# A change to a kernel

A Trainium2 kernel in raw Bass. Each change is traced through the code before it is run; then its result is given, and at the end why.

## The inputs

From the reference program:

~~~python
D_MODEL = 1024
BATCH = 1
SEQ = 1024
DEPTH = 2
CHUNK = 64
Q_BLOCK = 128
HEAD_DIM = 64
ROT_DIM = HEAD_DIM // 4
ROPE_THETA = 500000.0
EPS = 1e-6
N_FOX_HEADS = 8
N_DSA_HEADS = 8
N_IDX_HEADS = 8
IDX_DIM = 64
TOPK_MAX = 256
FOX_W = N_FOX_HEADS * HEAD_DIM
DSA_W = N_DSA_HEADS * HEAD_DIM
EVEN_SIZES = (FOX_W, FOX_W, FOX_W, N_FOX_HEADS,
              DSA_W, HEAD_DIM, HEAD_DIM,
              N_IDX_HEADS * IDX_DIM, IDX_DIM, N_IDX_HEADS)
EVEN_IN = FOX_W * 3 + N_FOX_HEADS + DSA_W + 2 * HEAD_DIM + N_IDX_HEADS * IDX_DIM + IDX_DIM + N_IDX_HEADS
EVEN_MIX = FOX_W + DSA_W
N_SWA_HEADS = 16
N_SWA_KV = 2
WINDOW = 128
WINDOW_CHUNKS = WINDOW // CHUNK
ODD_SIZES = (N_SWA_HEADS * HEAD_DIM, N_SWA_KV * HEAD_DIM, N_SWA_KV * HEAD_DIM)
ODD_IN = N_SWA_HEADS * HEAD_DIM + 2 * N_SWA_KV * HEAD_DIM
ODD_MIX = N_SWA_HEADS * HEAD_DIM
D_FF = 2816
CONV_W = 3
N_EVEN = (DEPTH + 1) // 2
N_ODD = DEPTH // 2
kernel_name = 'hybrid_fox_dsa_swa_convffn'
F32 = jnp.float32
def setup_inputs(seed: int = 0) -> dict:
    key = jax.random.key(seed)
    ks = jax.random.split(key, 16)
    n = jax.random.normal
    x = n(ks[0], (BATCH, SEQ, D_MODEL), F32)
    positions = (jax.random.randint(ks[1], (BATCH, 1), 0, 4096)
                 + jnp.arange(SEQ)[None, :]).astype(jnp.int32)
    norm_gains = 1.0 + 0.05 * n(ks[2], (DEPTH, 4, D_MODEL), F32)
    even_w_in = n(ks[3], (N_EVEN, D_MODEL, EVEN_IN), F32) * D_MODEL ** -0.5
    even_b_forget = 3.0 + 0.5 * n(ks[4], (N_EVEN, N_FOX_HEADS), F32)
    even_w_out = n(ks[5], (N_EVEN, EVEN_MIX, D_MODEL), F32) * EVEN_MIX ** -0.5
    odd_w_qkv = n(ks[6], (N_ODD, D_MODEL, ODD_IN), F32) * D_MODEL ** -0.5
    odd_sinks = 0.5 * n(ks[7], (N_ODD, N_SWA_HEADS), F32)
    odd_w_out = n(ks[8], (N_ODD, ODD_MIX, D_MODEL), F32) * ODD_MIX ** -0.5
    ffn_w_in = n(ks[9], (DEPTH, D_MODEL, 2 * D_FF), F32) * D_MODEL ** -0.5
    ffn_conv_w = n(ks[10], (DEPTH, CONV_W, 2 * D_FF), F32) * CONV_W ** -0.5
    ffn_conv_b = 0.01 * n(ks[11], (DEPTH, 2 * D_FF), F32)
    ffn_w_out = n(ks[12], (DEPTH, D_FF, D_MODEL), F32) * D_FF ** -0.5
    return {'x': x, 'positions': positions, 'norm_gains': norm_gains,
            'even_w_in': even_w_in, 'even_b_forget': even_b_forget, 'even_w_out': even_w_out,
            'odd_w_qkv': odd_w_qkv, 'odd_sinks': odd_sinks, 'odd_w_out': odd_w_out,
            'ffn_w_in': ffn_w_in, 'ffn_conv_w': ffn_conv_w, 'ffn_conv_b': ffn_conv_b,
            'ffn_w_out': ffn_w_out}
def setup_inputs(seed=0):
    import zlib
    import numpy as np
    out = dict(_drawn_inputs(seed))
    spreads = {}
    factors = {'odd_sinks': 8.0, 'ffn_conv_b': 4.343}
    for name, (base, spread) in spreads.items():
        noise = np.random.default_rng([zlib.crc32(name.encode()), seed]).standard_normal(out[name].shape)
        drawn = base * np.exp(spread * noise) if base else spread * noise
        out[name] = __import__('jax').numpy.asarray(drawn.astype(out[name].dtype))
    for name, factor in factors.items():
        out[name] = (out[name] * factor).astype(out[name].dtype)
    return out
~~~

## The kernel

This version passes the check below. Parts that the changes do not touch are left out, as marked.

~~~python
from contextlib import ExitStack
from itertools import accumulate
import numpy as np
import concourse.bass as bass
from concourse import mybir
F32 = mybir.dt.float32
F32R = mybir.dt.float32r
BF16 = mybir.dt.bfloat16
I32 = mybir.dt.int32
U32 = mybir.dt.uint32
ALU = mybir.AluOpType
ACT = mybir.ActivationFunctionType
AX = mybir.AxisListType
P = 128
T = 1024
D = 1024
KT = D // P
TB = T // P
HALF = 512
HD = 64
CHUNK = 64
# ... lines 22 to 25 left out
NH = 8
# ... lines 27 to 32 left out
C_OQ, C_OK, C_OV = 0, 1024, 1152
K_ID, K_TRI, K_SWA, K_DSA1, K_CHUNK = 0, 128, 256, 512, 640
K_FREQ, K_EPS, K_ONE, K_NROW, K_BIT, K_END = 768, 769, 770, 771, 780, 812
def constants():
# ... lines 37 to 42 left out
    kk = np.arange(2 * P)[None, :] // CHUNK - 2
# ... lines 44 to 56 left out
class Stage:
    used = []
    def __init__(self, nc, name):
        self.nc, self.name, self.ctx = nc, name, ExitStack()
# ... lines 61 to 66 left out
    def ps(self, name, shape):
        return self.ctx.enter_context(self.nc.psum_tensor(f"{self.name}_{name}", shape, F32))
    def sem(self, name):
        Stage.used.append(self.nc.alloc_semaphore(f"{self.name}_{name}"))
        return Stage.used[-1]
# ... lines 72 to 76 left out
class Halves:
    def __init__(self, hi, lo):
        self.hi, self.lo = hi, lo
# ... lines 80 to 104 left out
def in_order(text):
    return [(w.rstrip("0123456789"), int(w[len(w.rstrip("0123456789")):])) for w in text.split()]
# ... lines 107 to 113 left out
class FrontWeights:
# ... lines 115 to 117 left out
    EARLY = 2
    def __init__(self, st, w):
        self.raw = [st.sb(f"raw{s}", [P, KT, P], side="right") for s in range(2)]
        self.w_hi, self.w_lo = st.sb("w_hi", [P, 4, KT, P], F32R, side="right"), st.sb("w_lo", [P, 4, KT, P], F32R, side="right")
        self.prod = [st.ps(f"prod{s}", [P, T]) for s in range(2)]
        self.w_in = [st.sem(f"w_in{s}") for s in range(2)]
        self.hi_done, self.lo_done, self.prod_done = st.sem("hi_done"), st.sem("lo_done"), st.sem("prod_done")
        self.turns_in = st.sem("turns_in")
        self.w = w.rearrange("(k p) c -> p k c", p=P)
# ... lines 127 to 146 left out
    def lo(self, pool, n):
        pool.wait_ge(self.hi_done, n + 1)
        for k in range(0, KT, 2):
            lo = pool.tensor_tensor(self.w_lo[:, n % 4, k:k + 2], self.raw[n % 2][:, k:k + 2], self.w_hi[:, n % 4, k:k + 2].bitcast(F32), ALU.subtract)
# ... lines 151 to 156 left out
def setup_stage(nc, block, g, x, positions, norm_gains, conv_w, conv_b, b_forget, consts, gain, act, fw):
    with Stage(nc, "setup") as st:
# ... lines 159 to 162 left out
        rows = st.sb("rows", [88, 4, P])
# ... lines 164 to 167 left out
        ps = [st.ps(f"ps{i}", [P, KT, P]) for i in range(2)]
# ... lines 169 to 260 left out
        def _(dve):
            steps = [0]
# ... lines 263 to 321 left out
def even_front_stage(nc, block, g, fw, act, fqk, dq, fv, kk, dv, iw, isc, packs, select, rounds, pre, heads):
    N_KEY, N_MISC, N_IQ, N_FQK, N_DQ, N_FV = fw.N_KEY, fw.N_MISC, fw.N_IQ, fw.N_FQK, fw.N_DQ, fw.N_FV
    ROPED = [N_KEY] + [N_IQ + i for i in range(4)] + [N_DQ + i for i in range(4)]
    BLOCKS = range(2, TB)
    NB = len(BLOCKS)
    steps = [(h, b) for h in range(NH) for b in BLOCKS]
# ... lines 328 to 344 left out
    with Stage(nc, "front") as st:
# ... lines 346 to 356 left out
        H = [slice(h * HALF, (h + 1) * HALF) for h in range(2)]
# ... lines 358 to 492 left out
        def _(pool):
# ... lines 494 to 536 left out
            for c in range(0, T, T // 4):
                w = slice(c, c + T // 4)
                lo = pool.tensor_tensor(pre.k_lo[1][own, w], heads[1][2][own, w], pre.k_hi[1][own, w].bitcast(F32), ALU.subtract)
# ... lines 540 to 703 left out
    pre.hi_done, pre.lo_done, pre.bias_in, pre.fv_done, pre.fv_taken = pre_hi, pre_lo, pre_bias, fv_done, fv_taken
FIRST_ROPED = 13
SIGNS_BY_TILE = (0, 2, 4, 6, 8, 10, 12, 14, 16, 18, 20)
EARLY_ROUNDS = 26
KB = 1024
class OddFront:
    N_KEY, N_Q, N_V, N_ALL = 0, 1, 9, 10
    ROPED = list(range(9))
    COLUMN = [C_OK] + [C_OQ + P * i for i in range(8)] + [C_OV]
    PAIRS, ROWS = 4, 8
# ... lines 714 to 718 left out
    EARLY = 2
    def __init__(self, nc, g, st, base, act, new_act, w, sinks, early, w_mix, mix_rows, x_src, x_mid, gains, ps, stats, x_in, x_out, gain_in,
                 sq1, iv1, sq2, iv2, mixed, summed, h_ready):
        self.nc, self.g, self.act, self.new_act = nc, g, act, new_act
        self.w, self.sinks, self.w_mix, self.mix_rows = w, sinks, w_mix, mix_rows
        self.x_src, self.x_mid, self.gains, self.ps = x_src, x_mid, gains, ps
# ... lines 725 to 727 left out
        def at(nm, shape, dt, offset):
            return nc.alloc_sbuf_tensor_at(f"odd_{nm}", shape, dt, offset=offset)
        K = base
        self.mhi = [at(f"mhi{k}", [P, D], F32R, K + 4 * KB * k) for k in range(KT)]
        self.mraw = [at(f"mraw{k}", [P, D], F32, K + 32 * KB + 4 * KB * k) for k in range(KT)]
        self.mlo = [at(f"mlo{k}", [P, D], F32R, K + 32 * KB + 4 * KB * k) for k in range(KT)]
        W = K + 64 * KB
        self.raw = [at(f"raw{i}", [P, KT, P], F32, W + 4 * KB * (2 + i)) for i in range(2)]
# ... lines 736 to 758 left out
        rows = [self.ROWS, self.PAIRS]
# ... lines 760 to 769 left out
        self.w_in, self.sink_in = [st.sem(f"w_in{s}") for s in range(2)], st.sem("sink_in")
# ... lines 771 to 780 left out
        self.o_turned, self.o_hi_done, self.o_lo_done = st.sem("o_turned"), st.sem("o_hi_done"), st.sem("o_lo_done")
# ... lines 782 to 794 left out
    def where(self, n):
# ... lines 796 to 821 left out
    def sync(self, sp, load_up):
# ... lines 823 to 849 left out
        rows = self.x_src.rearrange("(b p) d -> b p d", p=P)
# ... lines 851 to 979 left out
    def gpsimd(self, pool):
# ... lines 981 to 988 left out
        for k in range(1, KT, 2):
            pool.wait_ge(self.m_hi, k + 1)
            for c in range(0, D, D // 4):
                w = slice(c, c + D // 4)
                lo = pool.tensor_tensor(self.mlo[k][:, w], self.mraw[k][:, w], self.mhi[k][:, w].bitcast(F32), ALU.subtract)
# ... lines 994 to 1013 left out
    def tensor(self, pe):
        N_KEY, N_V, N_Q, N_ALL, NG = self.N_KEY, self.N_V, self.N_Q, self.N_ALL, self.NG
        act, ident = self.act, self.g.const[:, K_ID:K_ID + P]
        H = [slice(h * HALF, (h + 1) * HALF) for h in range(2)]
# ... lines 1018 to 1256 left out
class Selection:
    ROUNDS = 31
    ORDER = (7, 2, 6, 3, 5, 4)
    BLOCKS = range(2, TB)
    BY_SIGN = (7, 6, 5)
    BY_COUNT = (4, 2, 3)
    def __init__(self, st, g, isc):
        nb = TB - 2
        self.g, self.isc, self.nb, self.n = g, isc, nb, 0
        self.rank = self.eq = None
        self.junk = [st.sb(f"junk{i}", [P, w], BF16, side="right") for i, w in enumerate((T, WIDTH[4]))]
        self.cnt, self.need, self.sgn, self.ok = (st.sb(x, [P, nb], side="right") for x in ("cnt", "need", "sgn", "ok"))
        self.need_early, self.minus = (st.sb(x, [P, nb], side="right") for x in ("need_early", "minus"))
        self.cand, self.upd = (st.sb(x, [P, nb], U32, side="right") for x in ("cand", "upd"))
        self.done, self.minus_ready, self.signed = st.sem("select_step"), st.sem("minus_ready"), st.sem("signed")
# ... lines 1272 to 1427 left out
class EarlyHeads:
    def __init__(self, nc, k_at, q_at, bias_at):
        def at(nm, shape, dt, offset):
            return nc.alloc_sbuf_tensor_at(f"pre_{nm}", shape, dt, offset=offset)
        self.k_hi = [at(f"k_hi{i}", [P, T], F32R, k_at + 4 * KB * i) for i in range(2)]
        self.k_lo = [at(f"k_lo{i}", [P, T], F32R, k_at + 4 * KB * (2 + i)) for i in range(2)]
        self.q = [at(f"q{i}", [P, T], F32R, q_at + 4 * KB * i) for i in range(2)]
        self.negc = [at(f"negc{i}", [P, T], F32, bias_at + 4 * KB * i) for i in range(2)]
# ... lines 1436 to 1442 stand in the diff
    last = [j - 1 for j in first[1:]] + [NPARTS - 1]
    RING, TURNS, AHEAD, EXP_AHEAD, NP, ROWS, GRP = 4, 2, 6, 4, 6, 8, 4
    BEHIND, PT = 2, 4
    HEADS = len(heads)
    FOX_PARTS = first[TB * NH]
    KEYS_AFTER = 4
    fox = lambda n: steps[n]["h"] < NH
    by_dve = [not fox(n) and c > 0 for n, c, e in parts]
    dve_upto = [sum(by_dve[:j + 1]) for j in range(NPARTS)]
    with Stage(nc, "mix") as st:
# ... lines 1453 to 1461 left out
        assert nc.sbuf_base <= pre.bias_at
        k_lo.append(nc.alloc_sbuf_tensor_at("mix_k_lo2", [P, T], F32R, offset=spare[0]))
        select.rank, select.eq = (nc.alloc_sbuf_tensor_at(f"mix_{x}", [P, T], F32, offset=at) for x, at in zip(("rank", "eq"), spare[1:]))
        S_ready, S_taken, exp_done, T_ready = (st.sem(x) for x in ("S_ready", "S_taken", "exp_done", "T_ready"))
        copied_act, copied_dve, summed, rs_ready, O_taken = (st.sem(x) for x in ("copied_act", "copied_dve", "summed", "rs_ready", "O_taken"))
        hi_packed, lo_packed, key_hi, key_lo, k_hi_packed, k_lo_packed = (
# ... lines 1468 to 1473 stand in the diff
        work = [0] + list(accumulate(select.chore_work(i, rounds) for i in range(chores)))
        due = [sum(w * spare_time[-1] < work[-1] * t for w in work[:-1]) for t in spare_time]
# ... lines 1476 to 1483 left out
        def pack_head_hi(act, h, what):
            x, r, k = heads[h]
            own, other = halves(r)
            if what == "own":
                act.wait_ge(S_ready, last[TB * (h - 1) - 1] + 1)
                act.activation(k_hi[h % 2][own, :], k[own, :], ACT.Copy).then_inc(k_hi_packed, 1)
            elif what == "other":
                act.activation(k_hi[h % 2][other, :], k[own, :], ACT.Copy).then_inc(k_hi_packed, 1)
# ... lines 1492 to 1494 left out
        def pack_sparse_keys(act, r):
            act.activation(k_hi[2][HD * r:HD * r + HD, :], dsa_keys, ACT.Copy).then_inc(key_hi, 1)
        def pack_head_lo(engine, h):
# ... lines 1498 to 1500 left out
            if h < NH:
                engine.wait_ge(k_hi_packed, 2 * (h - 2) + 1)
                own, other = halves(r)
                for i, to in enumerate((own, other)):
                    for c in range(0, T, T // 4):
                        w = slice(c, c + T // 4)
                        lo = engine.tensor_tensor(k_lo[h % 2][to, w], k[own, w], k_hi[h % 2][own, w].bitcast(F32), ALU.subtract)
# ... lines 1508 to 1528 left out
        def _(sp):
            sp.wait_ge(pre.fv_done, TB)
            for h in range(1, NH):
# ... lines 1532 to 1537 stand in the diff
            pool.wait_ge(pre.lo_done, 5)
            pool.wait_ge(first_other, 1)
            for c in range(0, T, T // 4):
                w = slice(c, c + T // 4)
                lo = pool.tensor_tensor(k_lo[1][other, w], heads[1][2][own, w], k_hi[1][own, w].bitcast(F32), ALU.subtract)
            lo.then_inc(first_other, 1)
            for h in range(2, HEADS):
                pack_head_lo(pool, h)
                if h == KEYS_AFTER:
                    pool.wait_ge(key_hi, 2)
                    for r in range(2):
                        pool.tensor_tensor(k_lo[2][HD * r:HD * r + HD, :], dsa_keys, k_hi[2][HD:P, :].bitcast(F32), ALU.subtract).then_inc(key_lo, 1)
            pool.wait_ge(lo_packed, HEADS - 2)
        @block.tensor
        def _(pe):
            def scores(j):
                n, c, e = parts[j]
                h, b, ks = steps[n]["h"], steps[n]["b"], key_slot(steps[n]["h"])
                if j == first[TB * h] and h < 2:
                    pe.wait_ge(pre.hi_done, h + 6)
                    pe.wait_ge(pre.lo_done, h + 4)
# ... lines 1559 to 1564 left out
                if j >= RING:
                    pe.wait_ge(S_taken, j - RING + 1)
# ... lines 1567 to 1591 left out
            pe.wait_ge(pre.fv_taken, TB)
# ... lines 1593 to 1599 left out
            pe.wait_ge(S_taken, NPARTS)
# ... lines 1601 to 1605 left out
        def _(act):
            def exp(n):
                nk = steps[n]["nk"]
                act.wait_ge(S_taken, last[n] + 1)
                act.activation(prob[:, n % NP, 0:nk], prob[:, n % NP, 0:nk], ACT.Exp,
                               bias=low[:, n % ROWS, last[n] - first[n]:last[n] - first[n] + 1], scale=-1.0).then_inc(exp_done, 1)
            def copy(j):
# ... lines 1613 to 1616 left out
                act.activation(pT[:, j % PT, 0:e - c], TR[j % TURNS][:, 0:e - c], ACT.Copy).then_inc(copied_act, 1)
            done = 0
            for j in range(NPARTS):
# ... lines 1620 to 1625 stand in the diff
                        pack_sparse_keys(act, h)
                    else:
                        pack_head_hi(act, h, what)
# ... lines 1629 to 1634 left out
        def _(dve):
            def bias_max(j):
# ... lines 1637 to 1641 left out
                if fox(n) and n % TB == 0 and n:
                    dve.wait_ge(negc_in[steps[n]["h"] % 2], 16 * ((steps[n]["h"] + 1) // 2))
                if i:
                    dve.wait_ge(S_taken, j)
                elif TB * NH + 2 <= n < TB * NH + TB:
                    select.settle(dve)
                dve.tensor_tensor_reduce(prob[:, n % NP, c:e], S[j % RING][:, 0:e - c], bias(n, c, e), -0.125,
                                         low[:, n % ROWS, i - 1:i] if i else BIG, ALU.add, ALU.min,
                                         low[:, n % ROWS, i:i + 1]).then_inc(S_taken, 1)
# ... lines 1651 to 1656 left out
            def normalise(grp):
# ... lines 1658 to 1661 left out
                dve.reciprocal(inv, sums[:, :, HD:HD + 1]).then_inc(rs_ready, 1)
                dve.wait_ge(rs_ready, grp + 1)
                dve.tensor_tensor(x["o"][:, x["b"]:x["b"] + GRP, x["col"]:x["col"] + HD], sums[:, :, 0:HD],
                                  inv.to_broadcast([P, GRP, HD]), ALU.mult).then_inc(O_taken, 1)
            dve.wait_ge(pre.bias_in, 16)
            groups = chore = 0
# ... lines 1668 to 1673 stand in the diff
                if 0 <= j - AHEAD < NPARTS and by_dve[j - AHEAD]:
                    copy(j - AHEAD)
                while groups < N // GRP and last[groups * GRP + GRP - 1] + AHEAD + BEHIND <= j:
# ... lines 1677 to 1688 stand in the diff
    NP = 7 * NS
    A11, S2, S1, S3, A12, S4, A22 = range(7)
    DT = FT // 2
# ... lines 1692 to 1700 stand in the diff
        t = nc.alloc_sbuf_tensor_at(f"{name}_{nm}", shape, dt, offset=offset)
        size = int(np.prod(shape[1:])) * (2 if dt == BF16 else 4)
        ends[0] = max(ends[0], offset + size)
        return t
    if odd_mixer:
        G, SMALL, RING, Y, RAW = base, base + 90 * KB, base + 90 * KB + 512, base + 114 * KB + 512, base + 122 * KB + 512
        odd_input, act = act, act_halves(nc, "odd_act", base + 130 * KB + 512)
    else:
        RING, RAW, Y, G = base, base + 24 * KB, base + 32 * KB, base + 40 * KB
        SMALL = base + 128 * KB
# ... lines 1711 to 1724 left out
    w_slots = [G + 56 * KB, G + 60 * KB] + [RING + 8 * KB * (c % 3) + 4 * KB * i for c in range(NT_UP - 3, NT_UP) for i in range(2)]
    NW, NB = len(w_slots), 8
    s_hi = [at(f"s_hi{i}", [P, QUARTER, P], F32R, a) for i, a in enumerate(w_slots)]
    s_lo = [at(f"s_lo{i}", [P, QUARTER, P], F32R, a + 2 * KB) for i, a in enumerate(w_slots)]
    w_sum = [at(f"w_sum{i}", [P, QUARTER, P], F32, G + 64 * KB + 2 * KB * i) for i in range(2)]
    up = {x: at(f"up_{x}", [P, T], F32, G + 68 * KB + 4 * KB * i) for i, x in enumerate("gv")}
    merged = at("merged", [P, HALF], F32, G + 76 * KB)
# ... lines 1732 to 1739 stand in the diff
            self.x = [at(f"x{i}{nm}", [P, D], F32, ring + 4 * KB * i) for i in range(2)]
            self.junk = at(f"junk{nm}", [P, D], BF16, ring + 8 * KB)
            self.h = [at(f"h{i}{nm}", [P, D], F32, th + 4 * KB * i) for i in range(2)]
    R = HALF_OF
    n_mid = Norm("m", G + 64 * KB, G + 72 * KB, Y)
    n_out = Norm("o", G + 22 * KB, G + 30 * KB, RAW)
    last_x = None if onward else at("x_last", [P, D], F32, RING + 4 * KB)
# ... lines 1747 to 1754 left out
    NR = 4
    raw_ring = [at(f"draw{i}", [P, HALF], F32, RAW + 2 * KB * i) for i in range(NR)]
    a11, a21, a22, a12 = quarters = [at(f"a{x}", [P, DT, HALF], F32, G + 22 * KB * i) for i, x in enumerate(("11", "21", "22", "12"))]
    s4_lo, s4_hi = (at(f"s4_{x}", [P, DT, HALF], F32R, G + a * KB) for a, x in ((0, "lo"), (44, "hi")))
    wt = at("wt", [P, DT, HALF], F32, R)
    c2 = at("c2", [P, TB // 2, D], F32, R + 32 * KB)
    c11 = at("c11", [P, TB // 2, HALF], F32, Y)
    raw_up = [at(f"raw{i}", [P, KT, P], F32, RAW + 4 * KB * i) for i in range(2)]
    raw_pair[1] = dict(zip("gv", raw_up))
# ... lines 1764 to 1770 stand in the diff
    wo = w_out[layer]
    off = {"g": 0, "v": FT}
    tapw = lambda x, t, i: g.conv[:, (layer * 3 + t) * 2 * FT + off[x] + i:(layer * 3 + t) * 2 * FT + off[x] + i + 1]
    biasw = lambda x, i: g.conv[:, 6 * 2 * FT + layer * 2 * FT + off[x] + i:6 * 2 * FT + layer * 2 * FT + off[x] + i + 1]
    rows_of = lambda t: t.rearrange("(b p) d -> b p d", p=P)
    ident = g.const[:, K_ID:K_ID + P]
    with Stage(nc, name) as st:
        st.sb("arena", [P, (194 * KB + 512 if odd_mixer else 129 * KB) // 4])
        raw_in = [st.sem(f"raw_in{i}") for i in range(2 if odd_mixer else 4)]
        gain_in = [st.sem(f"gain_in{i}") for i in range(2)]
        x_in, x_out = [st.sem(f"x_in{i}") for i in range(2)], [st.sem(f"x_out{i}") for i in range(2)]
        if not odd_mixer:
            mhi_done, mlo_done, rt1, rt2 = st.sem("mhi_done"), st.sem("mlo_done"), st.sem("rt1"), st.sem("rt2")
            o_turned, o_hi, o_lo = st.sem("o_turned"), st.sem("o_hi"), st.sem("o_lo")
# ... lines 1785 to 1801 left out
        row_in, wt_in = [st.sem(f"row_in{i}") for i in range(NR)], [st.sem(f"wt_in{i}") for i in range(4)]
# ... lines 1803 to 1807 left out
        tail_in, tail_out = (None, None) if onward else (st.sem("tail_in"), st.sem("tail_out"))
        out_sq1, out_rt1, out_iv1, out_mixed, out_summed = (st.sem(f"out_{x}") for x in ("sq1", "rt1", "iv1", "mixed", "summed"))
        out_gained = st.sem("out_gained")
        out_sq2, out_rt2, out_iv2, out_h, out_turned, out_hi, out_lo = (st.sem(f"out_{x}") for x in ("sq2", "rt2", "iv2", "h", "turned", "hi", "lo"))
# ... lines 1812 to 1818 stand in the diff
        MIXES = 0 if odd else TB
        if ahead:
            next_in, next_hi, next_lo = [st.sem(f"next_in{i}") for i in range(2)], st.sem("next_hi"), st.sem("next_lo")
            next_raw = [at(f"next_raw{i}", [P, KT, P], F32, unit(2 + i)) for i in range(2)]
            next_w = [[at(f"next_{part}{i}", [P, KT, P], F32R, unit(u + j)) for i, u in enumerate((0, 4))] for j, part in enumerate(("hi", "lo"))]
# ... lines 1824 to 1848 left out
        def wait_row(eng, q):
            eng.wait_ge(row_in[q % NR], 16 * (q // NR + 1))
# ... lines 1851 to 1853 left out
        def wait_quarter(eng, i):
            sems, u = (gated_in, NEAR.index(i)) if i < 2 * DT else (far_in, i - 2 * DT)
# ... lines 1856 to 1864 left out
        for q in range(-1, steps_of(P3)):
            early = {P7: "t3", P6: "t2", P4: "t4", P5: "t1"}.get((q + 1) // DT)
# ... lines 1867 to 1887 left out
        def weight_of(r, q):
            raw = raw_pair[raw_set(r)]
            return {A11: raw["g"][:, 0:QUARTER, :], A12: raw["g"][:, QUARTER:KT, :], S4: raw["g"][:, QUARTER:KT, :],
                    S3: raw["v"][:, 0:QUARTER, :], A22: raw["v"][:, QUARTER:KT, :], S1: w_sum[0][:], S2: w_sum[1][:]}[q]
        with nc.Block() as block:
            @block.sync
            def _(sp):
# ... lines 1895 to 1898 left out
                def load_x(n):
# ... lines 1900 to 1905 left out
                    src = rows_of(x_src if n < TB else x_mid)[n % TB]
                    sp.dma_start((n_mid if n < TB else n_out).x[n % 2][:], src).then_inc(x_in[n % 2], 16)
                def load_up(u):
                    if u >= 2:
                        sp.wait_ge(up_lo, u - 1)
# ... lines 1911 to 1917 stand in the diff
                    if r >= 2:
                        sp.wait_ge(s_lo_done, 7 * (r - 1))
                    elif raw_set(r) == 0:
                        wait_act(sp)
                    for j, x in enumerate("gv"):
# ... lines 1923 to 1929 left out
                def load_row(q):
# ... lines 1931 to 1937 left out
                    sp.dma_start(raw_ring[q % NR][:], wo[r * P:(r + 1) * P, c]).then_inc(row_in[q % NR], 16)
                def load_wt(j):
# ... lines 1940 to 1943 left out
                    sp.dma_start(wt[:, j, :], wo[(DT + j) * P:(DT + j + 1) * P, H[1]]).then_inc(wt_in[j % 4], 16)
                def load_quarter(i):
# ... lines 1946 to 1956 left out
                    sems, u = (gated_in, NEAR.index(i)) if x < 2 else (far_in, i - 2 * DT)
                    if u >= 4:
# ... lines 1959 to 1970 stand in the diff
                    load_gains(0, n_mid, gains[0], gains[1])
                    load_up(0)
# ... lines 1973 to 2025 left out
                if not onward:
                    sp.wait_ge(step_done, steps_of(P3))
                    sp.dma_start(last_x[:], rows_of(x_mid)[TB - 1]).then_inc(tail_in, 16)
# ... lines 2029 to 2035 left out
            def _(sc):
                def first(n, src):
# ... lines 2038 to 2040 left out
                    sc.activation(std1[:, n:n + 1], ss1[:, n:n + 1], ACT.Sqrt, bias=g.const[:, K_EPS:K_EPS + 1],
                                  scale=1.0 / D).then_inc(rt1, 1)
                def store_x(n):
                    sc.wait_ge(summed, n + 1)
                    sc.dma_start(rows_of(x_mid)[n], n_mid.x[n % 2][:]).then_inc(x_out[n % 2], 16)
                def second(n):
# ... lines 2047 to 2049 left out
                    sc.activation(std2[:, n:n + 1], ss2[:, n:n + 1], ACT.Sqrt, bias=g.const[:, K_EPS:K_EPS + 1],
                                  scale=1.0 / D).then_inc(rt2, 1)
                def split_h(n, src):
# ... lines 2053 to 2059 stand in the diff
                def step_hi(q):
                    p, j = divmod(q, DT)
                    if p < P3:
# ... lines 2063 to 2075 left out
                        sc.activation(a_slot(q)[0], a_source(q), ACT.Copy).then_inc(a_hi, 1)
# ... lines 2077 to 2090 left out
                    sc.activation(b_slot(q)[0], b_source(q), ACT.Copy).then_inc(b_hi, 1)
                    if p in (P5, P2) and (q - steps_of(P5)) % 2 == 0:
# ... lines 2093 to 2095 left out
                        sc.activation(s4_hi[:, n, :], a11[:, n, :], ACT.Copy).then_inc(s4_hi_done, 1)
                def keep(p, b):
                    sc.wait_ge(step_done, steps_of(p + 1))
                    dst, kept = {P1: (c11[:, b, :], p1_kept), P7: (c2[:, b, H[1]], p7_kept), P6: (c2[:, b, H[0]], u2_kept)}[p]
                    sc.activation(dst, out_bank(p, b), ACT.Copy).then_inc(kept, 1)
                def part_square(b):
                    sc.wait_ge(o11_done, b + 1)
                    sc.activation(n_out.junk[:, H[0]], c11[:, b, :], ACT.Square, accum_out=ss1[:, b:b + 1]).then_inc(part_sq, 1)
                    sc.wait_ge(part_sq, b + 1)
                def out_first(b):
# ... lines 2106 to 2116 left out
                    sc.activation(n_out.junk[:] if b < TB // 2 else n_out.junk[:, H[0]], src, ACT.Square, accum_out=ss1[:, n:n + 1]).then_inc(out_sq1, 1)
                    sc.wait_ge(out_sq1, b + 1)
                    sc.activation(std1[:, n:n + 1], ss1[:, n:n + 1], ACT.Sqrt, bias=shift, scale=1.0 / D).then_inc(out_rt1, 1)
                def out_second(b):
                    n = TB + b
                    if b == TB - 1 and not onward:
                        for i, h in enumerate(H):
                            sc.wait_ge(out_summed, TB + i)
                            sc.dma_start(rows_of(x_dst)[b][:, h], last_x[:, h]).then_inc(tail_out, 16)
                        return
                    sc.wait_ge(out_summed, b + 1)
                    sc.dma_start(rows_of(x_dst)[b], n_out.x[n % 2][:]).then_inc(x_out[n % 2], 16)
# ... lines 2129 to 2132 left out
                    sc.activation(std2[:, n:n + 1], ss2[:, n:n + 1], ACT.Sqrt, bias=g.const[:, K_EPS:K_EPS + 1],
                                  scale=1.0 / D).then_inc(out_rt2, 1)
                def out_split(b):
                    if not onward:
                        return
                    for i in range(2 * b, 2 * b + 2):
                        sc.wait_ge(out_turned, i + 1)
                        k = 4 * (i % 2)
                        sc.activation(act.block(act.hi, b)[:, k:k + 4, :], turn_bank(i).rearrange("p (k c) -> p k c", k=4), ACT.Copy).then_inc(out_hi, 1)
                def mix_and_norms():
                    for what, i in FIRST_STEPS:
                        if what == "heads":
# ... lines 2145 to 2152 stand in the diff
                        if b in (2, 3):
                            split_h(b - 2, ps[2 + b % 2])
                        first(b, ps[b % 2])
                        if b >= 3:
                            split_h(b - 1, ps[2 + (b - 1) % 2])
# ... lines 2158 to 2178 left out
                def token_sums_hi(k):
                    for j, i in enumerate((1, 3, 2)):
                        sc.wait_ge(t_sum, 4 * k + j + 1)
                        sc.activation(t_hi[i][:, k, :], t_raw[i][:, k, :], ACT.Copy).then_inc(t_hi_done, 1)
                def hi(m):
# ... lines 2184 to 2193 left out
                    sc.activation(s_hi[m % NW][:], weight_of(r, q), ACT.Copy).then_inc(s_hi_done, 1)
                def first_product(r):
# ... lines 2196 to 2198 left out
                    sc.activation(up["g"][:, H[0]], bank(7 * r + A11), ACT.Copy).then_inc(first_done, 1)
# ... lines 2200 to 2224 left out
                sc.activation(t_hi[4], t4_sum[:], ACT.Copy).then_inc(t4_hi_done, 1)
# ... lines 2226 to 2253 left out
                for what, b in LAST_STEPS:
# ... lines 2255 to 2264 left out
                    elif what == "next" and ahead:
                        sc.wait_ge(next_in[b], 16)
                        sc.wait_ge(step_done, steps_of(P3) + WHOLE)
                        sc.activation(next_w[0][b][:], next_raw[b][:], ACT.Copy).then_inc(next_hi, 1)
# ... lines 2269 to 2273 left out
            def _(pool):
# ... lines 2275 to 2306 left out
                for i in range(2 if ahead else 0):
                    pool.wait_ge(next_hi, i + 1)
                    for k in range(0, KT, 2):
                        lo = pool.tensor_tensor(next_w[1][i][:, k:k + 2], next_raw[i][:, k:k + 2], next_w[0][i][:, k:k + 2].bitcast(F32), ALU.subtract)
                    lo.then_inc(next_lo, 1)
            @block.tensor
            def _(pe):
# ... lines 2314 to 2395 left out
                def turn_heads(b):
                    if b >= 2:
                        pe.wait_ge(o_lo, b - 1)
                    for k in range(HALF // P if b < 2 else 0, KT):
                        part, c = heads[k * P // HALF], k * P % HALF
                        mm = pe.transpose(heads_bank(b)[:, k, :], part[:, b, c:c + P], ident)
# ... lines 2402 to 2421 stand in the diff
                        pe.wait_ge(o_lo, b + 1)
                        pe.wait_ge(mixed, b - 1)
                        mix_block(b, range(KT)).then_inc(mix_ready, 1)
                        if b == 2:
                            pe.wait_ge(o_lo, TB)
                            turn(0, ps[2])
# ... lines 2428 to 2494 left out
            def _(dve):
# ... lines 2496 to 2559 left out
                def weight_sums(r):
                    if r >= NS:
                        return
                    raw = raw_pair[raw_set(r)]
# ... lines 2564 to 2643 left out
                def out21(b):
                    dve.wait_ge(u2_kept, b + 1)
                    dve.wait_ge(step_done, steps_of(P4 + 1))
                    dve.tensor_tensor(c2[:, b, H[0]], c2[:, b, H[0]], out_bank(P4, b), ALU.add).then_inc(o21_done, 1)
                def out22(b):
                    dve.wait_ge(p7_kept, b + 1)
                    dve.wait_ge(step_done, steps_of(P5 + 1))
                    dve.tensor_tensor(c2[:, b, H[1]], c2[:, b, H[1]], out_bank(P5, b), ALU.add).then_inc(o22_done, 1)
                def part_bias():
                    dve.wait_ge(part_sq, TB // 2)
                    dve.tensor_scalar(std1[:, 0:TB // 2], ss1[:, 0:TB // 2], 1.0 / D, EPS, ALU.mult, ALU.add).then_inc(part_ready, 1)
# ... lines 2655 to 2659 left out
                def out_mix(b):
                    n, later = TB + b, b - TB // 2
                    if b == 0:
                        dve.wait_ge(gain_in[1], 32 if onward else 16)
# ... lines 2664 to 2672 left out
                    dve.tensor_tensor(out_h_of(b)[:, H[0]], c11[:, later, :], n_out.g1[:, H[0]], ALU.mult).then_inc(out_gained, 1)
                    dve.wait_ge(out_sq1, b + 1)
                    dve.tensor_tensor(out_h_of(b)[:, H[1]], out_bank(P3, later), n_out.g1[:, H[1]], ALU.mult).then_inc(out_mixed, 1)
# ... lines 2676 to 2711 left out
                def mix_and_norms():
                    for what, i in FIRST_STEPS:
                        if what == "heads":
# ... lines 2715 to 2724 stand in the diff
                        mix(b, ps[b % 2])
                        add(b)
                        if b >= 3:
                            split_h(b - 1, ps[2 + (b - 1) % 2])
                        scale(b)
                    split_h(TB - 1, ps[2 + (TB - 1) % 2])
                def lo_part(u):
                    dve.wait_ge(whi_done, u + 1)
                    dve.tensor_tensor(wlo[u % 3][:], raw_up[u % 2][:], whi[u % 3][:].bitcast(F32), ALU.subtract).then_inc(up_lo, 1)
# ... lines 2734 to 2799 left out
def build(nc, x, positions, norm_gains, even_w_in, even_b_forget, even_w_out, odd_w_qkv, odd_sinks, odd_w_out,
# ... lines 2801 to 2805 left out
    with Stage(nc, "main") as st:
# ... lines 2807 to 2814 left out
        x_mid = nc.dram_tensor("x_mid", [T, D], F32).ap()
        x_odd = nc.dram_tensor("x_odd", [T, D], F32).ap()
# ... lines 2817 to 2819 left out
            return Halves(*([scope.sb(f"{p}{h}", [P, KT, HALF], F32R, side=side) for h in range(2)] for p in ("hi", "lo")))
        o = Stage(nc, "o")
        bias = Stage(nc, "sel")
        isc = bias.sb("isc", [P, PACK[-1] + WIDTH[-1]], side="right")
        select = Selection(bias, g, isc)
# ... lines 2825 to 2830 stand in the diff
            setup_stage(nc, block, g, x, positions, norm_gains, ffn_conv_w, ffn_conv_b, even_b_forget, consts, row(0, 0), act, fw)
            with Stage(nc, "even") as ev:
                fv_at = -(-nc.sbuf_base // 32) * 32
                fv = ev.sb("fv", [P, TB, NH, VW])
                fqk_at = -(-nc.sbuf_base // 32) * 32
                fqk = ev.sb("fqk", [P, 8, T])
                dq = ev.sb("dq", [P, 4, T])
                kk = ev.sb("kk", [P, T])
# ... lines 2839 to 2843 left out
                early = EARLY_ROUNDS
                heads = [(fqk[:, h // 2, :], h % 2, fqk[:, 4 + h // 2, :]) for h in range(NH)]
                heads += [(dq[:, h // 2, :], h % 2, None) for h in range(NH)]
                pre = EarlyHeads(nc, act_at + 48 * KB, act_at - 8 * KB, act_at + 16 * KB)
# ... lines 2848 to 2851 left out
                ps = [trunk_ps.ps(f"ps{i}", [P, T]) for i in range(4)]
                o_dsa, o_fox = (o.sb(x, [P, TB, D // 2], side="right") for x in ("o_dsa", "o_fox"))
                dsa_bias = lambda b: (const[:, K_CHUNK:K_CHUNK + P] if b == 0 else const[:, K_DSA1:K_DSA1 + 2 * P] if b == 1
                                      else isc[:, packed(b)])
                steps = [dict(h=h, b=b, nk=(b + 1) * P, col=h * HD, o=o_fox, v=lambda kt, h=h: fv[:, kt, h, :])
# ... lines 2857 to 2863 stand in the diff
            o.__exit__(None, None, None)
# ... lines 2865 to 2871 stand in the diff
        trunk_ps.__exit__(None, None, None)
_INS = ['x', 'positions', 'norm_gains', 'even_w_in', 'even_b_forget', 'even_w_out', 'odd_w_qkv', 'odd_sinks',
# ... lines 2874 to 2884 left out
~~~

## The check

Each version is built for the chip and then run in the instruction-level simulator with its race detector on. The run must end, and the outputs must be finite and agree with the reference within bounds. A version can fail by a data race, a semaphore race, a deadlock, NaN or inf, wrong values, a read of memory that it has not written, or a refusal by the build. The simulator fills memory that was never written with NaN and refuses most reads of bytes that still belong to an earlier tile.

## Change 1, to the kernel above

~~~diff
--- before.py
+++ after.py
@@ -1436,7 +1436,20 @@
         self.mask_id, self.mask = (at(x, [P, P], F32R, bias_at + 8 * KB + 4 * P * i) for i, x in enumerate(("mask_id", "mask")))
         self.q_at, self.q_end = q_at, q_at + 8 * KB
         self.bias_at = bias_at
-def causal_stage(nc, block, g, ps, heads, dsa_keys, spare, steps, select, rounds, pre):
+class MixRows:
+    EARLY = 3
+    HI_SLOT = (3, 4, 5, 0, 2, 10, 14, 12)
+    LO_SLOT = (6, 7, 8, 1, 9, 11, 15, 13)
+    HI_AFTER_TURN = {5: 3, 6: 3, 7: 7}
+    LO_AFTER_TURN = {4: 1, 5: 5, 6: 5, 7: 8}
+    def __init__(self, nc, where, w_mix):
+        def at(nm, dt, slot):
+            return nc.alloc_sbuf_tensor_at(f"mixrow_{nm}", [P, D], dt, offset=where + 4 * KB * slot)
+        self.where, self.w = where, w_mix
+        self.hi = [at(f"hi{k}", F32R, a) for k, a in enumerate(self.HI_SLOT)]
+        self.lo = [at(f"lo{k}", F32R, a) for k, a in enumerate(self.LO_SLOT)]
+        self.raw = [at(f"raw{k}", F32, a) for k, a in enumerate(self.LO_SLOT[:self.EARLY])]
+def causal_stage(nc, block, g, ps, heads, dsa_keys, spare, steps, select, rounds, pre, rows):
     parts = [(n, c, min(x["nk"], c + HALF)) for n, x in enumerate(steps) for c in range(0, x["nk"], HALF)]
     N, NPARTS = len(steps), len(parts)
     first = [next(j for j, p in enumerate(parts) if p[0] == n) for n in range(N)]
@@ -1468,6 +1481,9 @@
             st.sem(x) for x in ("hi_packed", "lo_packed", "key_hi", "key_lo", "k_hi_packed", "k_lo_packed"))
         negc_in = [st.sem(f"negc_in{s}") for s in range(2)]
         first_other = st.sem("first_other")
+        row_in, row_hi, row_lo = (st.sem(x) for x in ("row_in", "row_hi", "row_lo"))
+        ROW_HI_AT = {NPARTS - 26 + 4 * k: k for k in range(rows.EARLY)}
+        ROW_LO_AT = {NPARTS - 24 + 4 * k: k for k in range(rows.EARLY)}
         chores = select.late_chores(rounds)
         CHORE_PARTS = first[TB * NH + TB - 1]
         spare_time = list(accumulate(4 * (e - c) + 20 if j >= AHEAD + BEHIND else 0 for j, (n, c, e) in enumerate(parts[:CHORE_PARTS])))
@@ -1532,6 +1548,9 @@
                 if h >= 2:
                     sp.wait_ge(S_taken, last[TB * (h - 1) - 1] + 1)
                 sp.dma_start(negc[h % 2][:], g.negc_dram[h:h + 1, :].partition_broadcast(P)).then_inc(negc_in[h % 2], 16)
+            sp.wait_ge(S_taken, FOX_PARTS)
+            for k in range(rows.EARLY):
+                sp.dma_start(rows.raw[k][:], rows.w[k * P:(k + 1) * P, :]).then_inc(row_in, 16)
         @block.gpsimd
         def _(pool):
             own, other = halves(1)
@@ -1620,6 +1639,9 @@
                 if j == 2:
                     own, other = halves(1)
                     act.activation(k_hi[1][other, :], heads[1][2][own, :], ACT.Copy).then_inc(first_other, 1)
+                if j in ROW_HI_AT:
+                    act.wait_ge(row_in, 16 * rows.EARLY)
+                    act.activation(rows.hi[ROW_HI_AT[j]][:], rows.raw[ROW_HI_AT[j]][:], ACT.Copy).then_inc(row_hi, 1)
                 if j in packing:
                     h, what = packing[j]
                     if what == "sparse":
@@ -1668,6 +1690,10 @@
             for j in range(NPARTS + AHEAD + BEHIND + 1):
                 if j < NPARTS:
                     bias_max(j)
+                if j in ROW_LO_AT:
+                    k = ROW_LO_AT[j]
+                    dve.wait_ge(row_hi, k + 1)
+                    dve.tensor_tensor(rows.lo[k][:], rows.raw[k][:], rows.hi[k][:].bitcast(F32), ALU.subtract).then_inc(row_lo, 1)
                 while j < CHORE_PARTS and chore < due[j]:
                     select.late_chore(dve, chore, rounds)
                     chore += 1
@@ -1677,12 +1703,13 @@
                     normalise(groups)
                     groups += 1
             dve.wait_ge(O_taken, N // GRP)
+            dve.wait_ge(row_lo, rows.EARLY)
 def act_halves(nc, name, offset):
     act = Halves(*([nc.alloc_sbuf_tensor_at(f"{name}_{p}{h}", [P, KT, HALF], F32R, offset=offset + 32 * KB * h + 16 * KB * i)
                     for h in range(2)] for i, p in enumerate(("hi", "lo"))))
     act.offset = offset
     return act
-def trunk_stage(nc, g, name, layer, act, w_mix, mix_rows, w_in, w_out, gains, x_src, x_mid, x_dst, onward, ps, odd_mixer=None, ahead=None, heads=None):
+def trunk_stage(nc, g, name, layer, act, w_mix, mix_rows, w_in, w_out, gains, x_src, x_mid, x_dst, onward, ps, odd_mixer=None, ahead=None, heads=None, rows=None):
     PLAIN = 3
     NT_UP = 2 * PLAIN
     NS = FT - PLAIN
@@ -1692,9 +1719,8 @@
     NQ = 7 * DT
     P1, P7, P6, P4, P5, P2, P3 = range(7)
     WHOLE = 5
-    MIX_PIECES = len(mix_rows(0))
-    MIX_ROWS = P // MIX_PIECES
-    MIX_LOADS = 0 if odd_mixer else 2 * MIX_PIECES
+    EARLY = rows.EARLY if rows else 0
+    MIX_LOADS = (0, 0) if odd_mixer else tuple(len(range(EARLY + i, KT, 4)) for i in range(2))
     base = -(-nc.sbuf_base // 32) * 32
     ends = [base]
     def at(nm, shape, dt, offset):
@@ -1732,8 +1758,7 @@
     gate_out = at("gate_out", [P, T], F32, G + 78 * KB)
     ss1, std1, inv1, ss2, std2, inv2 = (at(n, [P, 2 * TB], F32, SMALL + 64 * i)
                                         for i, n in enumerate(("ss1", "std1", "inv1", "ss2", "std2", "inv2")))
-    mhi = at("mhi", [P, KT, D], F32R, G)
-    mlo = at("mlo", [P, KT, D], F32R, G + 32 * KB)
+    assert rows is None or rows.where == G
     class Norm:
         def __init__(self, nm, rows, ring, th):
             self.g1, self.g2 = at(f"g1{nm}", [P, D], F32, rows), at(f"g2{nm}", [P, D], F32, rows + 4 * KB)
@@ -1764,7 +1789,7 @@
     raw_set = lambda r: (NS - 1 - r) % 2
     raw_far = [at(f"rawm{i}", [P, KT, P], F32, Y + 4 * KB * i) for i in range(2)]
     def raw_mix(k):
-        return raw_up[k] if k < 2 else raw_far[k - 2] if k < 4 else raw_mix(k - 4)
+        return (raw_up + raw_far)[(k - EARLY) % 4]
     flat = lambda t: t[:].rearrange("p k c -> p (k c)")
     H = [slice(h * HALF, (h + 1) * HALF) for h in range(2)]
     wi = w_in[layer].rearrange("(k p) c -> p k c", p=P)
@@ -1812,7 +1837,8 @@
         odd = odd_mixer and OddFront(nc, g, st, base, odd_input, act, *odd_mixer, w_mix, mix_rows, x_src, x_mid, gains, ps,
                                      ([ss1, ss2], [std1, std2], [inv1, inv2]), x_in, x_out, gain_in[0],
                                      sq1, iv1, sq2, iv2, mixed, summed, h_ready)
-        FIRST_STEPS = in_order("heads0 heads1 mix0 mix1 heads2 heads3 mix2 heads4 heads5 mix3 heads6 heads7 mix4 mix5 mix6 mix7")
+        FIRST_STEPS = in_order("heads0 heads1 heads2 mix3 heads3 heads4 mix4 heads5 mix5 heads6 mix6 heads7 mix7")
+        MIX_AFTER = (2, 3, 4, 6)
         heads_bank = lambda b: ps[2 + b % 2].rearrange("p (k c) -> p k c", k=KT)
         last_in = lambda n, ring: n + (NP - 1 - n) // ring * ring
         slot_free = lambda u: last_in(2 + u, NW) + 1
@@ -1911,7 +1937,7 @@
                     elif odd:
                         sp.wait_ge(odd.O_taken, odd.NG)
                     else:
-                        sp.wait_ge(mlo_done, 5 + u)
+                        sp.wait_ge(mlo_done, (KT - EARLY, 2)[u])
                     i, x = u // 2, "gv"[u % 2]
                     sp.dma_start(raw_up[u % 2][:], wi[:, :, (off[x] + i) * P:(off[x] + i + 1) * P]).then_inc(raw_in[u % 2], 16)
                 def load_pair(r):
@@ -1959,12 +1985,12 @@
                         sp.wait_ge(sems[u % 4], 16 * (u // 4))
                     sp.dma_start(quarters[x][:, j, :], gated_dram[f, :, H[h]]).then_inc(sems[u % 4], 16)
                 def mix_loads():
-                    for k in range(KT):
-                        if k >= 4:
-                            sp.wait_ge(mlo_done, k - 3)
-                        for i, r in enumerate(mix_rows(k)):
-                            sp.dma_start(flat(raw_mix(k))[MIX_ROWS * i:MIX_ROWS * (i + 1), :], w_mix[r:r + MIX_ROWS, :]).then_inc(raw_in[k % 4], 16)
-                        if k == 5:
+                    for k in range(EARLY, KT):
+                        m = k - EARLY
+                        if m >= 4:
+                            sp.wait_ge(mlo_done, m - 3)
+                        sp.dma_start(flat(raw_mix(k)), rows.w[k * P:(k + 1) * P, :]).then_inc(raw_in[m % 4], 16)
+                        if m == 3:
                             load_x(0)
                             load_x(1)
                     sp.wait_ge(o_turned, TB)
@@ -2053,7 +2079,7 @@
                     sc.wait_ge(turned, n + 1)
                     sc.activation(act.block(act.hi, n), src[:].rearrange("p (k c) -> p k c", k=KT), ACT.Copy).then_inc(hi_done, 1)
                 def split_w(s):
-                    sc.wait_ge(raw_in[s % 2], 16 * (MIX_LOADS + s // 2 + 1))
+                    sc.wait_ge(raw_in[s % 2], 16 * (MIX_LOADS[s % 2] + s // 2 + 1))
                     if s >= 3:
                         sc.wait_ge(tile_done, s - 2)
                     sc.activation(whi[s % 3][:], raw_up[s % 2][:], ACT.Copy).then_inc(whi_done, 1)
@@ -2145,8 +2171,10 @@
                             sc.wait_ge(o_turned, i + 1)
                             sc.activation(act.block(act.hi, i), heads_bank(i), ACT.Copy).then_inc(o_hi, 1)
                         else:
-                            sc.wait_ge(raw_in[i % 4], 16 * MIX_PIECES * (i // 4 + 1))
-                            sc.activation(mhi[:, i, :], flat(raw_mix(i)), ACT.Copy).then_inc(mhi_done, 1)
+                            sc.wait_ge(raw_in[(i - EARLY) % 4], 16 * ((i - EARLY) // 4 + 1))
+                            if i in rows.HI_AFTER_TURN:
+                                sc.wait_ge(o_turned, rows.HI_AFTER_TURN[i])
+                            sc.activation(rows.hi[i][:], flat(raw_mix(i)), ACT.Copy).then_inc(mhi_done, 1)
                     for b in range(TB):
                         if b < 3:
                             split_w(b)
@@ -2402,20 +2430,18 @@
                     mm.then_inc(o_turned, 1)
                 def mix_block(b, ks):
                     for k in ks:
-                        if b == 0:
-                            pe.wait_ge(mlo_done, k + 1)
+                        if b == 0 and k >= EARLY:
+                            pe.wait_ge(mlo_done, k - EARLY + 1)
                         mm = three_passes(pe, [ps[b % 2][:, h] for h in H], act.block(act.hi, b)[:, k, :], act.block(act.lo, b)[:, k, :],
-                                          [mhi[:, k, h] for h in H], [mlo[:, k, h] for h in H], k == 0, k == KT - 1)
+                                          [rows.hi[k][:, h] for h in H], [rows.lo[k][:, h] for h in H], k == 0, k == KT - 1)
                     return mm
                 def mix_blocks():
                     for b in range(TB):
                         turn_heads(b)
-                        if b in (3, 5, 7):
+                        if b in MIX_AFTER:
                             for two in range(2):
                                 pe.wait_ge(o_lo, two + 1)
-                                mix_block(two, [b // 2 - 1])
-                    for two in range(2):
-                        mix_block(two, [3])
+                                mix_block(two, [MIX_AFTER.index(b)])
                     for two in range(2):
                         mix_block(two, range(4, KT)).then_inc(mix_ready, 1)
                     for b in range(2, TB):
@@ -2715,10 +2741,10 @@
                             dve.wait_ge(o_hi, i + 1)
                             dve.tensor_tensor(act.block(act.lo, i), heads_bank(i), act.block(act.hi, i).bitcast(F32), ALU.subtract).then_inc(o_lo, 1)
                         else:
-                            dve.wait_ge(mhi_done, i + 1)
-                            if i:
-                                dve.wait_ge(o_turned, min(TB, 2 * i))
-                            dve.tensor_tensor(mlo[:, i, :], flat(raw_mix(i)), mhi[:, i, :].bitcast(F32), ALU.subtract).then_inc(mlo_done, 1)
+                            dve.wait_ge(mhi_done, i - EARLY + 1)
+                            if i in rows.LO_AFTER_TURN:
+                                dve.wait_ge(o_turned, rows.LO_AFTER_TURN[i])
+                            dve.tensor_tensor(rows.lo[i][:], flat(raw_mix(i)), rows.hi[i][:].bitcast(F32), ALU.subtract).then_inc(mlo_done, 1)
                     for b in range(TB):
                         if b in (2, 3):
                             split_h(b - 2, ps[2 + b % 2])
@@ -2825,6 +2851,7 @@
         eh = Stage(nc, "e_h")
         act = halves_of(eh, "right")
         act_at = nc.sbuf_top
+        rows = MixRows(nc, -(-nc.sbuf_base // 32) * 32 + (64 + 40) * KB, even_w_out[0])
         wring = Stage(nc, "wring")
         fw = FrontWeights(wring, even_w_in[0])
         with nc.Block() as block:
@@ -2857,7 +2884,7 @@
                          for h in range(NH) for b in range(TB)]
                 steps += [dict(h=NH + h, b=b, nk=(b + 1) * P, col=h * HD, o=o_dsa, v=lambda kt: dv[:, kt, :], bias=dsa_bias(b))
                           for h in range(NH) for b in range(TB)]
-                causal_stage(nc, block, g, ps, heads, kk[HD:P, :], [fqk_at + 4 * KB * i for i in (1, 0, 4)], steps, select, select.ROUNDS - early, pre)
+                causal_stage(nc, block, g, ps, heads, kk[HD:P, :], [fqk_at + 4 * KB * i for i in (1, 0, 4)], steps, select, select.ROUNDS - early, pre, rows)
         with Stage(nc, "rest") as rs:
             act = act_halves(nc, "rest", -(-nc.sbuf_base // 32) * 32)
             rs.sb("act", [P, 16 * KT * P])
@@ -2865,7 +2892,7 @@
             bias.__exit__(None, None, None)
             Stage.recycle(nc)
             early = trunk_stage(nc, g, "l0", 0, act, even_w_out[0], lambda k: [P * k], ffn_w_in, ffn_w_out, (row(0, 1), row(0, 2), row(0, 3), row(1, 0)),
-                        x[0], x_mid, x_odd, True, ps, ahead=(odd_w_qkv[0], OddFront.COLUMN), heads=(o_fox, o_dsa))
+                        x[0], x_mid, x_odd, True, ps, ahead=(odd_w_qkv[0], OddFront.COLUMN), heads=(o_fox, o_dsa), rows=rows)
             Stage.recycle(nc)
         trunk_stage(nc, g, "l1", 1, act, odd_w_out[0], lambda k: [HD * (4 * (k // 2) + k % 2), HD * (4 * (k // 2) + 2 + k % 2)], ffn_w_in, ffn_w_out, (row(1, 1), row(1, 2), row(1, 3), None),
                         x_odd, x_mid, out[0], False, ps, odd_mixer=(odd_w_qkv[0], odd_sinks, early))
~~~

### Trace

1. Hunks in order.
 - `MixRows`: 16 slots of 4 KiB at `where`, with `hi`, `lo` and `raw` (the first three lo slots).
 - `causal_stage`: semaphores `row_in`, `row_hi`, `row_lo`, and `ROW_HI_AT`, `ROW_LO_AT`.
 - SP: three row loads after `S_taken >= FOX_PARTS`.
 - ACT: three hi splits. DVE: three lo splits and a final wait.
 - `trunk_stage`: `rows`, `EARLY`, `MIX_LOADS` as a pair; `mhi`/`mlo` replaced by `rows`; `raw_mix` rotated by `EARLY`; new `FIRST_STEPS` and `MIX_AFTER`.
 - Trunk SP: `load_up` and `mix_loads` recounted. ACT: `split_w` and hi steps. PE: `mix_block`, `mix_blocks`. DVE: lo steps.
 - `build`: constructs `MixRows` and passes it.

2. Does `where` equal G? `where` is the aligned `sbuf_base` plus 104 KiB. In the trunk, "rest" reserves 16·8·128·4 = 64 KiB on the left, then `G = base + 40 * KB`, again 104 KiB. eh, bias and o use side="right", so the left base agrees on the printed lines, and `assert rows is None or rows.where == G` guards it.

3. Slot map. `HI_SLOT` (3,4,5,0,2,10,14,12) and `LO_SLOT` (6,7,8,1,9,11,15,13) cover 0..15 once each: 64 KiB, the range `mhi` and `mlo` had. `raw[k]` shares bytes with `lo[k]`. The subtract writes lo over raw in place, element for element at the same addresses and with two inputs; VectorE has no 2-port mode for `tensor_tensor`, so the half-split overlap hazard does not arise.

4. Early loads against buffers alive in the mix stage. Where do the heads' outputs lie? eh is 64 KiB on the right, and the thresholds (slot 9 after 1 turn, 10 after 3, 11 after 5, 12 after 7, 13 after 8, 14 after 3, 15 after 5) fit o_fox starting 38 to 40 KiB above `where`, with 2 KiB per block, and o_dsa 16 KiB higher. Taking 39: slot 10 ends at 44, touching fox blocks 0..2; slot 12 ends at 52, blocks up to 6; slot 14 ends at 60 against dsa at 55, blocks 0..2; slot 15 ends at 64, blocks up to 4. Every threshold is at least the number of turns needed. Early slots 3..8 span 12..36 KiB, below o_fox.

5. That puts `act_at` near `where` + 7 KiB and `bias_at` near +23. Raw slots 6..8 (24..36) cover `negc` and the masks. Is `negc` still read? DVE reads it for fox parts only; the sparse heads use `dsa_bias`. SP waits `S_taken >= FOX_PARTS`, which follows all fox reductions and, before them, fox scores on PE. All negc transfers were awaited before those reductions. No printed line shows a later mask read; the mask's readers are left out.

6. Hi slots 3 and 4 lie below `bias_at`, where stage "mix" may allocate up to `bias_at`. Its allocations are left out. fv, fqk, dq and kk make about 68 KiB, prob and pT some 32 more if fp32; slot 3 starts at 116 KiB. The total cannot be formed. The choice of slots 3..8 for the early rows and 0..2 for later ones fits an end below slot 3. This remains the open risk.

7. Mix-stage progress. Each head has 4·1 + 4·2 = 12 parts, so `FOX_PARTS` = 96 and `NPARTS` = 192. Hi at j = 166, 170, 174; lo at 168, 172, 176. ACT at 166 waits row_in 48, the full sum of three transfers, so no partial completion can satisfy it. SP needs S_taken 96 only. DVE at 168 waits row_hi 1; ACT reaches 166 needing S_taken for exps several parts behind (`EXP_AHEAD` 4). No cycle appears. The last DVE wait, `row_lo` 3, covers the block's end.

8. Trunk SP loads. k = 3..7, m = 0..4. Buffers: raw_up[0], raw_up[1], raw_far[0], raw_far[1], raw_up[0]. m = 4 waits mlo_done 1, which is k = 3's subtract. Sem values: raw_in[0] gets 16 then 32; raw_in[1], [2], [3] get 16. ACT waits 16 for k = 3..6 and 32 for k = 7. Matches.

9. `load_up(0)` waits mlo_done 5 (k = 7, last user of raw_up[0]); `load_up(1)` waits 2 (k = 4). `MIX_LOADS` = (len{3,7}, len{4}) = (2,1). `split_w(0)` waits 48, `split_w(1)` waits 32, `split_w(2)` 64. Correct. Any left-out use of `MIX_LOADS` as an integer would break, but none is printed. For the odd trunk it is (0, 0).

10. `load_x` now comes at m == 3 without an mlo_done wait ahead of it. Its targets start at G+72 KiB; o_dsa ends at about +71, at most +72 by the thresholds in step 4. The gains at G+64 still follow `sp.wait_ge(o_turned, TB)`. Closed by layout.

11. PE against ACT/DVE order. PE: turns 0,1,2 (o_lo 1), k=0 for both blocks (o_lo 1, 2). Turn 3 needs o_lo 2, k=1; turn 4 needs 3, k=2; turn 5 needs 4: DVE does heads2, mix3, heads3, and mix3 needs only the k=3 load and ACT. Turn 6 needs 5 (heads4). k=3 needs mlo_done 1. Turn 7 needs 6: heads5 follows mix4, whose lo needs one turn. mix5 needs 5 turns, and heads5 already required 6; mix6 needs 5 after heads6; mix7 needs 8 after heads7. Every wait is fed.

12. Accumulation order. Blocks 0 and 1 use ps[0] and ps[1], k = 0,1,2,3 and then 4..7, the first-matmul flag at k == 0 only. Turns go to ps[2] and ps[3], so no bank's group is broken. For k < 3 no semaphore is waited, since the mix block ended behind `row_lo` 3. For b = 0, k = 4..7 wait mlo_done 2..5; b = 1 comes after on the same queue.

13. Values. The trunk's even weights were rows P·k of `even_w_out[0]`; `rows.w[k * P:(k + 1) * P, :]` is the same data, split identically. Engines and dtypes match the earlier splits. `OddFront` still receives `mix_rows`. In the odd trunk rows is None and the printed uses of `rows.hi` sit in functions for the even mixer.

14. Later overwrites of G: the whole 64 KiB was live until the last mix block before and still is, so guards placed after mixing keep their meaning.

15. Weighing. No printed line gives a failure. The riskiest new access is ACT writing hi slots 3..5 in the running mix stage; for the raw slots the closing line is `sp.wait_ge(S_taken, FOX_PARTS)`, while the hi slots rest on unseen allocations. If that failed, a data race would come first. The forecast is a pass.

Verdict before the run: it passes the check (chance of passing: 80 in 100).

### Result

The version deadlocked.

~~~text
DeadlockException: Deadlock detected!
simulate(): machine quiescent with 15 timeline(s) still parked — deadlock:
  Core 0: DVE waits for ACT, ACT waits for DVE.
  Core 0: DVE is stuck at I-7619 (TensorTensor, kernel.py:1696): mix_row_hi (Sem179) is 0 and must be >= 1. ACT I-6653 (Activation, kernel.py:1644) would add 1, but comes 1 instruction after I-6651, where ACT is stuck; 2 more instructions would add to it.
  Core 0: ACT is stuck at I-6651 (Activation, kernel.py:1629): mix_S_taken (Sem161) is 169 and must be >= 170. DVE I-26719 (ISA, kernel.py:1670) would add 1, but comes 3 instructions after I-7619, where DVE is stuck; 22 more instruc
~~~

## Trying a fix

DVE stands at the lo split of row 0, waiting `mix_row_hi >= 1`; ACT stands in `exp`, waiting `mix_S_taken >= 170`, ahead of the hi split. `NPARTS` is 192, so `ROW_HI_AT` starts at 166 and `ROW_LO_AT` at 168. After `bias_max(168)` the count is 169. The exp with `last[n] = 169` is likely issued at j = 165, `EXP_AHEAD` 4 parts early, and DVE's part 169 comes after its blocked split. The `NPARTS - 24` line set this off. Rows 1 and 2 repeat it: exps to parts 173 and 177 need 174 and 178, while DVE stops at 173 and 177. By the `S_taken` counts the lo split must trail by at least 3 parts. Moving it keeps the loads and hi splits in place. The message is cut inside ACT's line.

~~~diff
--- before.py
+++ after.py
@@ -1484,5 +1484,5 @@
         row_in, row_hi, row_lo = (st.sem(x) for x in ("row_in", "row_hi", "row_lo"))
         ROW_HI_AT = {NPARTS - 26 + 4 * k: k for k in range(rows.EARLY)}
-        ROW_LO_AT = {NPARTS - 24 + 4 * k: k for k in range(rows.EARLY)}
+        ROW_LO_AT = {NPARTS - 20 + 4 * k: k for k in range(rows.EARLY)}
         chores = select.late_chores(rounds)
         CHORE_PARTS = first[TB * NH + TB - 1]
~~~

The lo splits move to parts 172, 176 and 180, where `S_taken` has reached 173, 177 and 181 against the 170, 174 and 178 that ACT likely needs first. A later lo split asks nothing more of ACT's earlier work, and all three stay inside the DVE loop before the final `row_lo` wait. No bytes or counts change. The deadlock hid the rest of the run, so left-out allocations under hi slots 3 to 5, or the trunk's reordered waits, may still fail. Chance of passing: 82 in 100.

The patched version passed the check.

The run confirms that the deadlock is gone and that it hid no second fault in the simulator; the patched version was not run on a chip. The patch is a cure: `bias_max(169)`, whose increment brings `S_taken` to the 170 that ACT waited for, now precedes the first lo split. It gives up no load or split of the change and only places three subtracts later. The place of each exp in ACT's loop stays a guess at left-out lines, as the try says; that ACT stood in an exp ahead of its first hi split is in the message.

## Why change 1 failed

ACT and DVE each work through their instructions in order, so a wait inserted in one loop also holds back every increment behind it. If the partner needs one of those increments before it reaches the instruction that ends the wait, neither can go on. The Trainium skill's TensorE page calls the ScalarE and VectorE queues strict FIFO, so a chip would hang too (not run).

Before the change, DVE had no wait on a row copy between `bias_max(j)` and `bias_max(j + 1)`. Its printed copies and normalising steps trail: `copy(j - AHEAD)` is 6 parts behind, and `normalise` waits for `AHEAD + BEHIND` parts. That lag likely left ACT room to run ahead with its exps.

The trace in hindsight. Step 7 went wrong: "ACT reaches 166 needing S_taken for exps several parts behind (`EXP_AHEAD` 4). No cycle appears." The direction was assumed, against the constant's own name.

Comparing the lead of 4 with the gap of 2 between `NPARTS - 26` and `NPARTS - 24` would have raised the doubt. The same step checked DVE's need of ACT but put no number on the `S_taken` value that ACT needs before its copy.

Step 15 therefore ranked the wrong risk. The patched version keeps the hi slots 3 to 5 unchanged and shows no race in the simulator.

To carry over. When paired work is inserted into two in-order engine loops that already feed each other, compare the distance between the insertion points with how far the one engine runs ahead on the other's semaphore. Do this with real values at the first insertion.
